# A change to a kernel

A Trainium2 kernel in Tile. Each change is traced through the code before it is run; then its result is given, and at the end why.

## The inputs

From the reference program:

~~~python
D_MODEL = 1024
BATCH = 1
SEQ = 256
DEPTH = 2
DEC_BATCH = 1
DEC_SEQ = 512
PAST_LEN = 128
M_HEADS = 4
M_QK_DIM = 256
M_V_DIM = 256
M_CHUNK = 128
M_IN = 2 * M_HEADS * M_QK_DIM + 2 * M_HEADS * M_V_DIM + 4 * M_HEADS
A_HEADS = 16
A_KV_HEADS = 4
A_GROUP = A_HEADS // A_KV_HEADS
A_HEAD_DIM = 64
WINDOW = 128
A_BLOCK = 128
A_SPAN = A_BLOCK + 2 * WINDOW
A_IN = A_HEADS * A_HEAD_DIM + 2 * A_KV_HEADS * A_HEAD_DIM
NUM_BUCKETS = 32
MAX_DISTANCE = 128
D_FF = 2816
CONV_WIDTH = 3
EPS = 1e-6
N_MIXERS = 2
N_MLSTM_LAYERS = (DEPTH + 1) // 2
N_ATTN_LAYERS = DEPTH // 2
kernel_name = 'hybrid_mlstm_swa_convffn_encoder'
_drawn_inputs = setup_inputs
def setup_inputs(seed: int = 0) -> dict:
    key = jax.random.key(seed)
    ks = jax.random.split(key, 24)
    nrm = lambda k, shape, s: jax.random.normal(k, shape, jnp.float32) * s
    d = D_MODEL
    ig_bias = nrm(ks[6], (N_MLSTM_LAYERS, 2, 1, M_HEADS), 0.1)
    f_bias = 3.0 + 3.0 * jax.random.uniform(ks[7], (N_MLSTM_LAYERS, 2, 1, M_HEADS), jnp.float32)
    b_gate = jnp.concatenate([ig_bias, f_bias], axis=2).reshape(N_MLSTM_LAYERS, 4 * M_HEADS)
    return {
        'x_prompt': nrm(ks[0], (BATCH, SEQ, d), 1.0),
        'x_sample': nrm(ks[1], (DEC_BATCH, DEC_SEQ, d), 1.0),
        'c_prompt': nrm(ks[2], (BATCH, d), 1.0),
        'c_sample': nrm(ks[3], (DEC_BATCH, d), 1.0),
        'adaln_w': nrm(ks[4], (DEPTH, d, 6 * d), 0.5 * d ** -0.5),
        'adaln_b': nrm(ks[5], (DEPTH, 6 * d), 0.02),
        'norm_g': 1.0 + nrm(ks[8], (DEPTH, 2, d), 0.05),
        'mlstm_w_in': nrm(ks[9], (N_MLSTM_LAYERS, d, M_IN), d ** -0.5),
        'mlstm_b_gate': b_gate,
        'mlstm_head_g': 1.0 + nrm(ks[10], (N_MLSTM_LAYERS, M_HEADS, M_V_DIM), 0.05),
        'mlstm_w_out': nrm(ks[11], (N_MLSTM_LAYERS, M_HEADS * M_V_DIM, d), (M_HEADS * M_V_DIM) ** -0.5),
        'attn_w_in': nrm(ks[12], (N_ATTN_LAYERS, d, A_IN), d ** -0.5),
        'attn_sink': nrm(ks[13], (N_ATTN_LAYERS, A_HEADS), 0.5),
        'attn_w_out': nrm(ks[14], (N_ATTN_LAYERS, A_HEADS * A_HEAD_DIM, d), (A_HEADS * A_HEAD_DIM) ** -0.5),
        'rel_bias': nrm(ks[15], (NUM_BUCKETS, A_HEADS), 0.5),
        'ffn_w_up': nrm(ks[16], (DEPTH, d, 2 * D_FF), d ** -0.5),
        'ffn_conv_w': nrm(ks[17], (DEPTH, CONV_WIDTH, 2 * D_FF), CONV_WIDTH ** -0.5),
        'ffn_conv_b': nrm(ks[18], (DEPTH, 2 * D_FF), 0.02),
        'ffn_w_down': nrm(ks[19], (DEPTH, D_FF, d), D_FF ** -0.5),
        'final_g': 1.0 + nrm(ks[20], (d,), 0.05),
    }
def setup_inputs(seed=0):
    import zlib
    import numpy as np
    out = dict(_drawn_inputs(seed))
    spreads = {}
    factors = {'mlstm_head_g': 6.641, 'attn_sink': 40.988, 'rel_bias': 2.807, 'ffn_conv_b': 7.192}
    for name, (base, spread) in spreads.items():
        noise = np.random.default_rng([zlib.crc32(name.encode()), seed]).standard_normal(out[name].shape)
        drawn = base * np.exp(spread * noise) if base else spread * noise
        out[name] = __import__('jax').numpy.asarray(drawn.astype(out[name].dtype))
    for name, factor in factors.items():
        out[name] = (out[name] * factor).astype(out[name].dtype)
    return out
~~~

## The kernel

This version passes the check below. Parts that the changes do not touch are left out, as marked.

~~~python
from contextlib import ExitStack, contextmanager
import numpy as np
import concourse.bacc as bacc
import concourse.bass as bass
import concourse.tile as tile
from concourse import mybir
from concourse.bass_utils import run_bass_kernel_spmd
F32 = mybir.dt.float32
R = mybir.dt.float32r
AF = mybir.ActivationFunctionType
ALU = mybir.AluOpType
P = 128
D = 1024
KC = D // P
T = 768
SEQS = ((256, 768), (0, 256))
SAMPLE, PROMPT = (256, 768, 0), (0, 256, 1)
RANGES = ((256, 512, 0), (512, 768, 0), PROMPT)
H = T // 2
HALVES = ((0, H, None), (H, T, None))
GAP = 4
TG = T + GAP
DEPTH = 2
FF = 2816
FC = FF // P
NPART = FC // 2
EPS = 1e-6
LAG = 3
GROUP = 3
HELD = float("inf")
BIG = 1.0e30
WINDOW = 128
NG = 0
AB = NG + 32
CW = AB + 96
CB = CW + 264
HG = CB + 88
FG = HG + 8
SK = FG + 8
BG = SK + 16
CT = BG + 2
NCST = CT + 16
ID = 0
MF = ID + P
MB = MF + P
OH = MB + P
NKC = OH + 512
U_MIN = 0
U_MOUT = 16
U_AIN = 20
U_AOUT = 26
U_FFN = 30
N_UNITS = U_FFN + DEPTH * NPART * 3
PAIRED = (0, 4, 1, 5, 2, 6, 3, 7)
def col(t):
    return t + (GAP if t >= 256 else 0)
def pieces(c0, c1):
    return [(max(c0, s0), min(c1, s1), q) for q, (s0, s1) in enumerate(SEQS) if max(c0, s0) < min(c1, s1)]
class Norm:
    def __init__(self, net, xt, rng, apply, on_pe=2, last=False, adds=None):
        self.net, self.xt, self.rng, self.apply = net, xt, rng, apply
        self.adds = adds or net.nc.gpsimd
        self.n = rng[1] - rng[0]
        self.sums = []
        self.on_pe = on_pe
        self.last = last
    def x(self, c):
        return self.xt[c // 4][:, c % 4, self.rng[0] : self.rng[1]]
    def square(self, c):
        net = self.net
        sq = net.tmp([P, self.n])
        net.nc.scalar.activation(sq, self.x(c), AF.Square)
        self.sums.append(sq)
        if 2 <= len(self.sums) and self.count < KC - self.on_pe:
            acc = self.sums[0]
            self.adds.tensor_tensor(acc, acc, self.sums.pop(), ALU.add)
        self.count += 1
    count = 0
    def stages(self):
        net, nc = self.net, self.net.nc
        yield 0.0
        nb = self.n // P
        pm = net.pa()
        for b in range(nb):
            for i, sq in enumerate(self.sums):
                net.mm(pm[:, 2 * b : 2 * b + 2], sq[:, b * P : (b + 1) * P], net.inv, i == 0, i == len(self.sums) - 1)
        r = net.nt.tile([P, nb], F32, tag="nr", name=net.nm("nr"), bufs=3)
        mean = pm[:, : 2 * nb].rearrange("p (b s) -> p b s", s=2)[:, :, 0]
        if self.last:
            nc.scalar.activation(r, mean, AF.Copy, bias=EPS)
        else:
            nc.vector.tensor_scalar(r, mean, EPS, None, ALU.add)
        nc.gpsimd.tensor_tensor(r, r, net.mhalf[:, :nb], ALU.pow)
        yield 2.0
        pr = net.pa()[:, : self.n]
        for b in range(nb):
            net.mm(pr[:, b * P : (b + 1) * P], r[:, b : b + 1].to_broadcast([P, P]), net.ident, True, True)
        yield from self.apply(self.x, pr, self.rng)
    def run(self):
        for c in range(KC):
            self.square(c)
        for _ in self.stages():
            pass
class Net:
    def __init__(self, tc, ctx, io):
        self.tc, self.nc, self.io = tc, tc.nc, io
        pool = lambda n, **k: ctx.enter_context(tc.tile_pool(name=n, bufs=1, **k))
# ... lines 108 to 115 left out
        self.n = 0
        self.fill = iter(())
        self.pend = []
    def start(self, rng, gen):
        self.pend.append([next(gen), rng, gen])
    def tick(self, us):
        for p in list(self.pend):
            if p[0] is not HELD:
                p[0] -= us
            if p[0] <= 0:
                p[0] = next(p[2], None)
                if p[0] is None:
                    self.pend.remove(p)
    def advance(self, rng, until=None):
        for p in list(self.pend):
            while p[1] == rng and p[0] != until:
                p[0] = next(p[2], None)
                if p[0] is None:
                    self.pend.remove(p)
                if until is None:
                    break
    def take(self, rng):
        (p,) = [p for p in self.pend if p[1] == rng]
        self.pend.remove(p)
        return p[2]
    def ready(self, rng):
        for p in list(self.pend):
            if p[1][0] < rng[1] and rng[0] < p[1][1]:
                for _ in p[2]:
                    pass
                self.pend.remove(p)
    def nm(self, s):
        self.n += 1
        return f"{s}_{self.n}"
    @contextmanager
    def banks(self, fixed):
        with self.tc.tile_pool(name="ps", bufs=1, space=bass.MemoryType.PSUM) as self.pb:
            self.bank = [self.pb.tile([P, 512], F32, name=self.nm("ps")) for _ in range(4)] if fixed else None
            yield
    def ps(self):
        if self.bank is None:
            return self.pb.tile([P, 512], F32, tag="ps", name=self.nm("ps"), bufs=4)
        self.turn += 1
        return self.bank[self.turn % 4]
    def pa(self):
        return self.psp.tile([P, 512], F32, tag="pa", name=self.nm("pa"), bufs=4)
    def slab(self, shape, dt=F32):
        return self.big.tile(shape, dt, tag="slab", name=self.nm("slab"), bufs=6)
    def tmp(self, shape, dt=F32):
        return self.nt.tile(shape, dt, tag="nt", name=self.nm("nt"), bufs=8)
    def cst(self, col, n=1):
        return self.cstt[:, col : col + n]
    def mm(self, out, lhsT, rhs, start, stop):
        self.nc.tensor.matmul(out, lhsT, rhs, start=start, stop=stop)
    def fp_copy_split(self, hi, lo, src, scale=None):
        nc = self.nc
        if scale is None:
            nc.scalar.copy(hi, src)
            return nc.vector.tensor_tensor(lo, src, hi.bitcast(F32), ALU.subtract)
        else:
            nc.scalar.activation(hi, src, AF.Copy, scale=scale)
            return nc.vector.scalar_tensor_tensor(lo, src, scale, hi.bitcast(F32), ALU.mult, ALU.subtract)
    def raw(self, src):
        t = self.stg.tile([P, 1024], F32, tag="raw", name=self.nm("raw"), bufs=5)
        self.nc.sync.dma_start(t, src)
        return t
    def load(self, u, h):
        return self.raw(self.io["w"][u, :, h * 1024 : (h + 1) * 1024])
    def split(self, src):
        hi = self.stg.tile([P, 1024], R, tag="whi", name=self.nm("whi"), bufs=3)
        lo = self.stg.tile([P, 1024], R, tag="wlo", name=self.nm("wlo"), bufs=3)
        self.fp_copy_split(hi, lo, src)
        return hi, lo
    def halves(self, u):
        for h in range(2):
            yield h, self.split(self.load(u, h))
    def step(self, gen, n=1):
        for _ in range(n):
            next(gen, None)
    def gemmT(self, w, q, act=None):
        for o in self.gemmT_steps(w, q, act):
            pass
        self.tick((5.2, 2.6)[q])
        return o
    def gemmT_steps(self, w, q, act=None):
        s0, s1 = SEQS[q]
        wh, wl = (t.rearrange("p (k m) -> p k m", k=KC) for t in w)
        ps = self.ps()
        o = ps[:, : s1 - s0]
        for k in range(KC):
            if act is None:
                ah, al = self.hh[:, k, s0:s1], self.hl[:, k, s0:s1]
            else:
                ah, al = act(k, s0, s1)
            self.mm(o, wh[:, k], ah, k == 0, False)
            self.mm(o, wh[:, k], al, False, False)
            self.mm(o, wl[:, k], ah, False, k == KC - 1)
            yield o
    def window(self, items):
        bank = {}
        for rng in RANGES:
# ... lines 217 to 219 left out
            for i, (w, consume) in enumerate(items):
                if (i, q) not in bank:
                    bank[i, q] = self.pa() if q else self.ps()
                wh, wl = (t.rearrange("p (k m) -> p k m", k=KC) for t in w)
                o = bank[i, q][:, c0 - s0 : c1 - s0]
# ... lines 225 to 230 left out
                if c1 == s1:
                    consume(q, bank[i, q][:, : s1 - s0])
    def gemmN(self, u, evac):
        ws = []
        for _, (hi, lo) in self.halves(u):
            ws.append((hi.rearrange("p (k m) -> p k m", k=4), lo.rearrange("p (k m) -> p k m", k=4)))
        for t in range(T // P):
            ps = self.ps()
            o = ps[:, :256]
            for k in range(KC):
                wh, wl = ws[k // 4]
                ah, al = self.hh[:, k, t * P : (t + 1) * P], self.hl[:, k, t * P : (t + 1) * P]
                self.mm(o, ah, wh[:, k % 4], k == 0, False)
                self.mm(o, al, wh[:, k % 4], False, False)
                self.mm(o, ah, wl[:, k % 4], False, k == KC - 1)
            evac(t, o)
    def setup(self):
        nc, io, cp = self.nc, self.io, self.cp
        self.cstt = cp.tile([P, NCST], F32, name="cstt")
        nc.sync.dma_start(self.cstt, io["cst"])
        self.kct = cp.tile([P, 3 * P], F32, name="kct")
        nc.sync.dma_start(self.kct[:, :P], io["kc"][:, :P])
        self.ident = self.kct[:, ID : ID + P]
        self.ones = cp.tile([P, P], F32, name="ones")
        nc.vector.memset(self.ones, 1.0)
        self.inv = cp.tile([P, 2], F32, name="inv")
        nc.vector.memset(self.inv, 1.0 / D)
        self.mhalf = cp.tile([P, 8], F32, name="mhalf")
        nc.vector.memset(self.mhalf, -0.5)
        self.silc = cp.tile([P, KC, 32], F32, name="silc")
# ... lines 261 to 264 left out
        self.mod = [cp.tile([P, 48, 2], F32, name=f"mod{l}") for l in range(DEPTH)]
        self.gain = [[cp.tile([P, KC, 2], F32, name=f"gain{l}{i}") for i in range(2)] for l in range(DEPTH)]
        self.zh = self.hp.tile([P, 4, 4, H], R, name="zh")
        self.zl = self.hp.tile([P, 4, 4, H], R, name="zl")
        flat = lambda z: z.rearrange("p a b c -> p (a b c)").rearrange("p (k t) -> p k t", k=KC)
        self.hh, self.hl = flat(self.zh), flat(self.zl)
    def load_x(self, src, ranges=RANGES, xt=None):
        xt = xt or [self.slab([P, 4, T]) for _ in range(2)]
        for c0, c1, _ in ranges:
            for i in range(2):
                self.nc.sync.dma_start(xt[i][:, :, c0:c1], src[:, 4 * i : 4 * i + 4, c0:c1])
        return xt
    def save_x(self, xt, dst, rng):
        c0, c1, _ = rng
        for i in range(2):
            self.nc.sync.dma_start(dst[:, 4 * i : 4 * i + 4, c0:c1], xt[i][:, :, c0:c1])
    def adaln(self, l, th):
        nc = self.nc
        hold = None
        def fetch(i):
            nonlocal hold
            k, h = divmod(i, 2)
            c0 = th * 2048 + h * 1024
            src = self.io["adaln_w"][l, k * P : (k + 1) * P, c0 : c0 + 1024]
            if k < 2:
                return self.raw(src)
            z = (i - 4) % 3
            if z == 0:
                hold = self.slab([P, 3, 1024])
            nc.sync.dma_start(hold[:, z], src)
            return hold[:, z]
        ps = self.ps()
        for i in range(2 * KC):
            k, h = divmod(i, 2)
            cur = fetch(i)
            for g in range(2):
# ... lines 301 to 303 left out
                )
            if i < 2 * KC - 1 and h:
                yield
        sb = self.stg.tile([P, 2, 256], F32, tag="raw", name=self.nm("sb"), bufs=5)
        sb = [sb[:, z] for z in range(2)]
# ... lines 309 to 320 left out
        if th == 0:
            for s in range(2):
# ... lines 323 to 329 left out
                )
        yield
    def adaln_g(self, l, grp):
        nc = self.nc
# ... lines 334 to 336 left out
        part = fetch(0)
        yield
        ps = self.ps()
        for k in range(KC):
# ... lines 341 to 348 left out
            if k < KC - 1:
                yield
        sb = self.stg.tile([P, 2, P], F32, tag="raw", name=self.nm("sb"), bufs=5)
        nc.vector.tensor_copy(sb[:, 0], ps[:, :P])
# ... lines 353 to 362 left out
        if i is not None:
            for s in range(2):
# ... lines 365 to 367 left out
                )
        yield
    def adaln_v(self, l, pool):
        nc = self.nc
# ... lines 372 to 376 left out
        raw = fetch(*rows[0])
        yield
        for grp, k in rows:
            if k == 0:
                acc = pool.tile([P, 2, 1024], F32, tag="ada", name=self.nm("ada"), bufs=1)
# ... lines 382 to 384 left out
            for s in range(2):
                w = self.silc[:, k, s : s + 1]
                if k == 0:
                    nc.vector.tensor_scalar(acc[:, s], row, w, None, ALU.mult)
                else:
                    stt(acc[:, s], row, w, acc[:, s], ALU.mult, ALU.add)
            if k < KC - 1:
                yield
                continue
            ps = self.ps()
# ... lines 395 to 398 left out
            sb = self.stg.tile([P, 2, 256], F32, tag="raw", name=self.nm("sb"), bufs=5)
# ... lines 400 to 413 left out
            if i is not None:
                for s in range(2):
# ... lines 416 to 418 left out
                    )
            yield
    def modulated(self, l, i):
        nc = self.nc
        def apply(x, pr, rng):
            c0, c1, q = rng
            for c in range(KC):
                t = self.tmp([P, c1 - c0])
                sh = self.mod[l][:, 24 * i + c, q : q + 1]
                nc.vector.scalar_tensor_tensor(t, x(c), self.gain[l][i][:, c, q : q + 1], pr, ALU.mult, ALU.mult)
                hi, lo = self.hh[:, c, c0:c1], self.hl[:, c, c0:c1]
                nc.scalar.activation(hi, t, AF.Identity, bias=sh)
                nc.vector.scalar_tensor_tensor(lo, t, sh, hi.bitcast(F32), ALU.add, ALU.subtract)
            return ()
        return apply
    def scaled(self, x, pr, rng):
        for c in range(KC):
            self.nc.vector.tensor_tensor(x(c), x(c), pr, ALU.mult)
        return ()
    def modulate(self, xt, rng, l, i):
        c0, c1, q = rng
        for c in range(KC):
            x = xt[c // 4][:, c % 4, c0:c1]
            self.nc.vector.tensor_scalar(
                x, x, self.gain[l][i][:, c, q : q + 1], self.mod[l][:, 24 * i + c, q : q + 1], ALU.mult, ALU.add
            )
            self.fp_copy_split(self.hh[:, c, c0:c1], self.hl[:, c, c0:c1], x)
    def output(self, x, pr, rng):
# ... lines 447 to 449 left out
        for c in range(KC):
            if c in (2, 5, 7):
                nc.scalar.activation(x(c), x(c), AF.Copy, scale=self.cst(FG + c))
                nc.gpsimd.tensor_tensor(x(c), x(c), side, ALU.mult)
            else:
                nc.vector.scalar_tensor_tensor(x(c), x(c), self.cst(FG + c), pr, ALU.mult, ALU.mult)
            self.nc.sync.dma_start(self.io["y"][:, c, rng[0] : rng[1]], x(c))
            if c % 2:
                yield 1.3
    def resid(self, xt, o, l, gc, c, rng):
        c0, c1, q = rng
        x = xt[c // 4][:, c % 4, c0:c1]
        self.nc.vector.scalar_tensor_tensor(x, o, self.mod[l][:, gc + c, q : q + 1], x, ALU.mult, ALU.add)
    def out_proj(self, u0, act, xt, l, apply):
        def tiles():
            kept = []
            for u in range(4):
                for h, w in self.halves(u0 + u):
                    kept.append(w)
                    yield 0, 2 * u + h, w
            for c in (5, 6, 7):
                yield 1, c, kept[c]
            yield 1, 4, self.split(self.load(u0 + 2, 0))
            for u in range(2):
                for h, w in self.halves(u0 + u):
                    yield 1, 2 * u + h, w
        norms = [Norm(self, xt, half, apply, last=True, adds=self.nc.vector) for half in HALVES]
        self.turn = 1
        for i, (z, c, w) in enumerate(tiles()):
            if i in (KC, 2 * KC - 1):
                yield
            c0, c1, _ = HALVES[z]
            o = self.ps()[:, : c1 - c0]
# ... lines 483 to 489 left out
    def product(self, o, w, act, c0, c1):
        wh, wl = (t.rearrange("p (k m) -> p k m", k=KC) for t in w)
        for k in range(KC):
            if act is None:
                ah, al = self.hh[:, k, c0:c1], self.hl[:, k, c0:c1]
            else:
                ah, al = act(k, c0, c1)
            self.mm(o, wh[:, k], ah, k == 0, False)
            self.mm(o, wh[:, k], al, False, False)
            self.mm(o, wl[:, k], ah, False, k == KC - 1)
    def mlstm(self, pool, gw, xt):
        nc, io = self.nc, self.io
        T6 = T // P
        G = 36
        A = self.slab([P, 4, T])
        B = self.slab([P, 4, T])
# ... lines 506 to 508 left out
        def gates(q, o):
            s0, s1 = SEQS[q]
            nc.scalar.activation(gi[:, s0:s1], o[0:G], AF.Identity, bias=self.cstt[0:G, BG : BG + 1])
            nc.scalar.activation(gf[:, s0:s1], o[64 : 64 + G], AF.Identity, bias=self.cstt[0:G, BG + 1 : BG + 2])
        def keep(t, i, c):
            def evac(q, o):
                s0, s1 = SEQS[q]
                self.fp_copy_split(t[:, 0, c, s0:s1], t[:, 1, c, s0:s1], o, (1.0 / 16.0, None)[i])
            return evac
        qt0 = self.slab([P, 2, 2, T], R)
        ws = [(gw, gates)] + [(w, keep(qt0, 0, c)) for c, w in self.halves(U_MIN)]
        self.load_x(io["x"], RANGES[2:], xt)
        nc.sync.dma_start(self.kct[:, P:], io["kc"][:, P : 3 * P])
# ... lines 522 to 524 left out
        self.start(PROMPT, norm.stages())
        self.window(ws)
        nc.scalar.preload_act_table_set("natural_log_exp_and_others")
        nc.scalar.activation(ex, gf, AF.Abs)
        nc.scalar.activation(ex, ex, AF.Exp, scale=-1.0)
        nc.scalar.activation(ex, ex, AF.Ln, bias=self.ones[0:G, 0:1])
        nc.vector.tensor_scalar(lf, gf, 0.0, None, ALU.min)
        nc.vector.tensor_tensor(lf, lf, ex, ALU.subtract)
        scan = nc.vector.tensor_tensor_scan
# ... lines 534 to 542 left out
        md = self.dp.tile([G, T], F32, name="mrows")
        nc.sync.dma_start(md, M)
        aT = pool.tile([P, T6, G], F32, name="aT")
        eT = pool.tile([P, T6, G], F32, name="eT")
        def columns(src, dst):
            pt = self.pa()[:, : T6 * G]
            for t in range(T6):
                nc.tensor.transpose(pt[:, t * G : (t + 1) * G], src[:, t * P : (t + 1) * P], self.ident[0:G, 0:G])
            nc.vector.tensor_copy(dst, pt.rearrange("p (t g) -> p t g", g=G))
        hsT = [self.slab([P, 4, T]) for _ in range(2)]
        for h in range(4):
# ... lines 554 to 565 left out
            for i in range(2):
                if h == 0 and i == 0:
                    qk.append(qt0)
                    continue
                t = self.slab([P, 2, 2, T], R)
                for c, w in self.halves(U_MIN + 3 * h + i):
                    for q in range(2):
                        keep(t, i, c)(q, self.gemmT(w, q))
                        if h and (q <= c or h > 1):
                            self.step(self.fill)
                    if h:
                        self.step(self.fillp)
                qk.append(t)
            qt, kt = qk
            def values():
                v = self.slab([P, 2, T6, 258], R)
                nc.vector.memset(v[:, 0, :, 256:258].bitcast(F32), 1.0)
                nc.vector.memset(v[:, 1, :, 256:258].bitcast(F32), 0.0)
                def evac(t, o):
                    self.fp_copy_split(v[:, 0, t, :256], v[:, 1, t, :256], o)
                    if t % 2 == 0:
                        self.step(self.fill)
                    elif h:
                        self.step(self.fillp)
                self.gemmN(U_MIN + 3 * h + 2, evac)
                return v
            if h == 0:
                v = values()
                columns(a, aT)
            pts = {}
            for q, (s0, s1) in enumerate(SEQS):
                n = (s1 - s0) // P
                for j in range(n):
                    kj = s0 // P + j
                    ks = slice(kj * P, (kj + 1) * P)
                    S = self.pa()[:, : s1 - s0]
# ... lines 602 to 605 left out
                    w = (n + 1) * P
                    nb = (j + 1) * P
                    E = pool.tile([P, 640], F32, tag="E", name=self.nm("E"), bufs=2)
                    ab = aT[:, kj, 32 + h : 33 + h]
                    af = aT[:, kj, h : h + 1]
                    act = nc.scalar.activation
                    if j:
                        act(E[:, : j * P], mb[:, 1, s0 : s0 + j * P], AF.Exp, bias=ab, scale=-1.0)
                    act(E[:, j * P : nb], mb[:, 3, ks], AF.Exp, bias=ab, scale=-1.0)
                    act(E[:, nb : nb + P], mb[:, 2, ks], AF.Exp, bias=af, scale=-1.0)
                    if j < n - 1:
                        act(E[:, nb + P : w], mb[:, 0, (kj + 1) * P : s1], AF.Exp, bias=af, scale=-1.0)
                    nc.vector.tensor_tensor(E[:, :nb], S[:, :nb], E[:, :nb], ALU.mult)
                    nc.vector.tensor_tensor(E[:, nb:w], S[:, j * P :], E[:, nb:w], ALU.mult)
                    if q == 0:
                        t = [pool.tile([P, 640], R, tag="PT", name=self.nm("PT"), bufs=8) for _ in range(2)]
                        self.fp_copy_split(t[0][:, :w], t[1][:, :w], E[:, :w])
                        pts[q, j, 0] = [x[:, nb:w] for x in t]
                        pts[q, j, 1] = [x[:, :nb] for x in t]
                    else:
                        for d, cols in ((0, slice(nb, w)), (1, slice(0, nb))):
                            m = cols.stop - cols.start
                            pts[q, j, d] = [self.tmp([P, m], R) for _ in range(2)]
                            self.fp_copy_split(*pts[q, j, d], E[:, cols])
            if h:
                v = values()
            if h == 0:
                nc.vector.tensor_tensor(F, F, M, ALU.add)
                nc.scalar.activation(F, F, AF.Exp, scale=-1.0)
                columns(F, eT)
            ss = pool.tile([P, T6], F32, tag="ss", name=self.nm("ss"), bufs=2)
            for q, (s0, s1) in enumerate(SEQS):
# ... lines 638 to 640 left out
                for i in range(n):
                    ti = s0 // P + i
                    hs = pool.tile([P, 256], F32, tag="hs", name=self.nm("hs"), bufs=4)
                    hq.append(hs)
                    dn = pool.tile([P, 2], F32, tag="dn", name=self.nm("dn"), bufs=4)
                    out = []
                    for d in range(2):
                        o = self.pa()[:, :258]
                        js = range(0, i + 1) if d == 0 else range(i, n)
                        for j in js:
                            ph, pl = pts[q, j, d]
                            c0 = (i - j) * P if d == 0 else i * P
                            tj = s0 // P + j
                            self.mm(o, ph[:, c0 : c0 + P], v[:, 0, tj], j == js[0], False)
# ... lines 655 to 663 left out
                    sq = pool.tile([P, 256], F32, tag="sq", name=self.nm("sq"), bufs=1)
# ... lines 665 to 682 left out
        for u in range(4):
            for c, w in self.halves(U_MIN + 12 + u):
                ch = 2 * u + c
                for q, (s0, s1) in enumerate(SEQS):
                    o = self.gemmT(w, q)
                    self.step(self.fill)
                    sg = pool.tile([P, s1 - s0], F32, tag="E", name=self.nm("sg"), bufs=2)
                    nc.scalar.activation(sg, o, AF.Sigmoid)
# ... lines 691 to 693 left out
    def swa(self, pool):
        nc, io = self.nc, self.io
        oh = pool.tile([33, 512], F32, tag="t", name="oh", bufs=4)
        nc.sync.dma_start(oh, io["kc"][0:33, OH : OH + 512])
        rb = pool.tile([33, 16], F32, name="rb")
        nc.vector.memset(rb[32:33], 1.0)
        nc.sync.dma_start(rb[0:32], io["rel_bias"])
        def halves2(o, hh, ll, p0):
            src = o[p0 : p0 + 64]
            for b in (p0, 64 - p0):
                nc.scalar.copy(hh[b : b + 64], src)
            for b in (p0, 64 - p0):
                nc.vector.tensor_tensor(ll[b : b + 64], src, hh[p0 : p0 + 64].bitcast(F32), ALU.subtract)
        kk = [self.slab([P, 2, 2, T], R) for _ in range(2)]
        def keys(c):
            def evac(q, o):
                s0, s1 = SEQS[q]
                for e in range(2):
                    halves2(o, kk[c][:, e, 0, s0:s1], kk[c][:, e, 1, s0:s1], 64 * e)
            return evac
        qts = [None] * 4
        def queries(u, c):
            if c == 0:
                qts[u] = self.slab([P, 4, T], R)
            qt = qts[u]
            def evac(q, o):
                s0, s1 = SEQS[q]
                for e in range(2):
                    src = o[64 * e : 64 * e + 64]
                    hi = qt[64 * e : 64 * e + 64, 2 * c + e, s0:s1]
                    lo = qt[64 - 64 * e : 128 - 64 * e, 2 * c + e, s0:s1]
                    nc.scalar.activation(hi, src, AF.Copy, scale=0.125)
                    nc.vector.scalar_tensor_tensor(lo, src, 0.125, hi.bitcast(F32), ALU.mult, ALU.subtract)
            return evac
        items = [(w, keys(c)) for c, w in self.halves(U_AIN)]
        rest = self.halves(U_AIN + 2)
        items.append((next(rest)[1], queries(0, 0)))
        self.window(items)
        pb = self.pa()[0:16]
        self.mm(pb, rb, oh, True, True)
        bs = pool.tile([16, 512], F32, tag="t", name="bs", bufs=4)
        nc.scalar.copy(bs, pb)
        bd = self.dp.tile([16, 512], F32, name="brow")
        nc.sync.dma_start(bd, bs)
        v = pool.tile([P, T // P, 256], F32, name="vn")
        self.gemmN(U_AIN + 1, lambda t, o: nc.scalar.copy(v[:, t], o))
        _, w = next(rest)
        evac = queries(0, 1)
        for q in range(2):
            evac(q, self.gemmT(w, q))
        att = [self.slab([P, 4, T]) for _ in range(2)]
        def project(u):
            for c, w in self.halves(U_AIN + 2 + u):
                evac = queries(u, c)
                for q in range(2):
                    for o in self.gemmT_steps(w, q):
                        yield
                    evac(q, o)
        def pack(c):
            for s0, s1 in SEQS:
                self.fp_copy_split(self.hh[:, c, s0:s1], self.hl[:, c, s0:s1], att[c // 4][:, c % 4, s0:s1])
        class Block:
            pass
        blocks = []
        for j in range(8):
            for q, (s0, s1) in enumerate(SEQS):
                n = (s1 - s0) // P
                for i in range(n):
                    b = Block()
                    b.j, b.q, b.i, b.n, b.s0, b.s1 = j, q, i, n, s0, s1
                    b.lo = max(0, i - 1)
                    b.nk = min(n - 1, i + 1) - b.lo + 1
                    b.K = b.nk * P
                    blocks.append(b)
        bias = {}
        po = {}
        def scores(b):
            j, kv = b.j, b.j // 2
            if j not in bias:
                bias[j] = []
                for e in range(2):
                    bt = pool.tile([P, 384], F32, tag="bt", name=self.nm("bt"), bufs=3)
                    row = bd[2 * j + e : 2 * j + e + 1]
                    nc.sync.dma_start(
                        bt, bass.AP(tensor=row.tensor, offset=row.offset, ap=[[1, P], [1, 384]])
                    )
                    bias[j].append(bt)
            co = (b.lo - b.i + 1) * P
            k0 = b.s0 + b.lo * P
            q0 = b.s0 + b.i * P
            K = b.K
            b.t = t = pool.tile([P, 2, 384], F32, tag="t", name=self.nm("t"), bufs=4)
            st = pool.tile([P, 8], F32, tag="st", name=self.nm("st"), bufs=6)
            rm, mx, sm, rd = (st[:, 2 * z : 2 * z + 2] for z in range(4))
            for e in range(2):
                S = self.pa()[:, :K]
                qb = qts[j // 2][:, 2 * (j % 2) + e, q0 : q0 + P]
                for z in range(2):
                    self.mm(S, qb, kk[kv // 2][:, kv % 2, z, k0 : k0 + K], z == 0, z == 1)
                nc.vector.tensor_tensor_reduce(
                    out=t[:, e, :K], in0=S, in1=bias[j][e][:, 384 - co - K : 384 - co][:, ::-1], op0=ALU.add, op1=ALU.max,
                    scale=1.0, scalar=-BIG, accum_out=rm[:, e : e + 1],
                )
            sk = self.cst(SK + 2 * j, 2)
            nc.vector.tensor_tensor(mx, rm, sk, ALU.max)
            nc.vector.tensor_tensor(rd, sk, mx, ALU.subtract)
            nc.vector.tensor_scalar(mx, mx, -1.0, None, ALU.mult)
            for e in range(2):
                nc.scalar.activation(
                    t[:, e, :K], t[:, e, :K], AF.Exp, bias=mx[:, e : e + 1], accum_out=sm[:, e : e + 1]
                )
            nc.scalar.activation(rd, rd, AF.Exp)
            nc.vector.tensor_tensor(rd, rd, sm, ALU.add)
            nc.vector.reciprocal(rd, rd)
            for e in range(2):
                nc.gpsimd.tensor_scalar(t[:, e, :K], t[:, e, :K], rd[:, e : e + 1], 1.0, ALU.mult, ALU.mult)
        def flip(b):
            b.pt = pool.tile([P, 2, 384], F32, tag="pt", name=self.nm("pt"), bufs=5)
            for e in range(2):
                pp = self.pa()[:, : b.K]
                for kb in range(b.nk):
                    ks = slice(kb * P, (kb + 1) * P)
                    nc.tensor.transpose(pp[:, ks], b.t[:, e, ks], self.ident)
                if e:
                    nc.vector.tensor_copy(b.pt[:, e, : b.K], pp)
                else:
                    nc.scalar.copy(b.pt[:, e, : b.K], pp)
        def values(b):
            j, kv = b.j, b.j // 2
            if b.i == 0:
                po[j, b.q] = self.ps()
            o = po[j, b.q]
            for kb in range(b.nk):
                for e in range(2):
                    self.mm(
                        o[64 * e : 64 * e + 64, b.i * P : (b.i + 1) * P],
                        v[:, b.s0 // P + b.lo + kb, kv * 64 : (kv + 1) * 64],
                        b.pt[:, e, kb * P : (kb + 1) * P],
                        kb == 0,
                        kb == b.nk - 1,
                    )
            if b.i == b.n - 1:
                nc.scalar.copy(att[j // 4][:, j % 4, b.s0 : b.s1], o[:, : b.s1 - b.s0])
        fill = iter(())
        nb = len(blocks)
        packed = 0
        for x in range(nb + LAG + 1):
            if x < nb:
                if x % 12 == 0:
                    for _ in fill:
                        pass
                    u = x // 12 + 1
                    fill = project(u) if u < 4 else iter(())
                scores(blocks[x])
            for _ in range(3):
                next(fill, None)
            if LAG <= x < nb + LAG:
                flip(blocks[x - LAG])
            if x > LAG and (x - LAG) % GROUP == 0:
                for b in blocks[x - LAG - GROUP : x - LAG]:
                    values(b)
                if x >= 36 and b.i == b.n - 1 and b.q == 1:
                    while packed <= b.j:
                        pack(packed)
                        packed += 1
        return None
    B11, B21, T2, T3, T1, T4, B22 = range(7)
    def quarter(self, i):
        y = lambda z: z.rearrange("p j k t -> p (j k) t")
        if i < 2:
            return [[y(z)[:, 4 * i + k] for k in range(4)] for z in (self.yh, self.yl)]
        if i < 6:
            return [[y(z)[:, 4 * i - 8 + k] for k in range(4)] for z in (self.zh, self.zl)]
        return self.b22
    def combined(self, l, i, pool):
        nc = self.nc
        one = lambda dt: pool.tile([P, H], dt, tag="bq", name=self.nm("bq"), bufs=8)
        full = {}
        def put(j, k, src):
            hi, lo = self.quarter(j)
            return self.fp_copy_split(hi[k], lo[k], src)
        def modulate(b, c, x, pr, rng):
            c0, c1, _ = rng
            for p0, p1, q in pieces(c0, c1):
                s = slice(p0 - c0, p1 - c0)
                sh = self.mod[l][:, 24 * i + c, q : q + 1]
                nc.vector.scalar_tensor_tensor(
                    b[:, s], x(c)[:, s], self.gain[l][i][:, c, q : q + 1], pr[:, s], ALU.mult, ALU.mult
                )
                nc.scalar.activation(b[:, s], b[:, s], AF.Identity, bias=sh)
        def apply(x, pr, rng):
            if rng[0] == 0:
                for c in range(KC):
                    full[c] = one(F32)
                    modulate(full[c], c, x, pr, rng)
                    put((self.B11, self.B21)[c // 4], c % 4, full[c])
                return
            (_, _, q), = pieces(*rng[:2])
            held = self.slab([P, KC, H])
            stt = nc.vector.scalar_tensor_tensor
            sh = lambda c: self.mod[l][:, 24 * i + c, q : q + 1]
            dsh = pool.tile([P, 4], F32, name="dsh")
            nc.vector.tensor_tensor(
                dsh, self.mod[l][:, 24 * i + 4 : 24 * i + 8, q], self.mod[l][:, 24 * i : 24 * i + 4, q], ALU.subtract
            )
            def scale(c):
                stt(held[:, c], x(c), self.gain[l][i][:, c, q : q + 1], pr, ALU.mult, ALU.mult)
            late = []
            def put_late(j, k, src):
                hi, lo = self.quarter(j)
                nc.scalar.copy(hi[k], src)
                flush()
                late.append((lo[k], src, hi[k].bitcast(F32)))
            def flush():
                while late:
                    nc.vector.tensor_tensor(*late.pop(), ALU.subtract)
            for k in range(4):
                scale(k)
                stt(full[k], held[:, k], sh(k), full[k], ALU.add, ALU.subtract)
                put_late(self.T1, k, full[k])
                yield HELD
            scale(4)
            flush()
            for k in range(1, 4):
                scale(4 + k)
            yield HELD
            for k in range(4):
                stt(full[k], held[:, 4 + k], sh(4 + k), full[k], ALU.add, ALU.subtract)
                put_late(self.T2, k, full[k])
                yield HELD
            for k in range(4):
                nc.vector.tensor_tensor(full[4 + k], full[4 + k], full[k], ALU.subtract)
                put_late(self.T4, k, full[4 + k])
                yield HELD
            self.b22 = [[one(R) for _ in range(4)] for _ in range(2)]
            for k in range(4):
# ... lines 930 to 932 left out
                stt(lo, held[:, 4 + k], sh(4 + k), hi.bitcast(F32), ALU.add, ALU.subtract)
            yield HELD
            for k in range(4):
                stt(held[:, k], held[:, 4 + k], dsh[:, k : k + 1], held[:, k], ALU.add, ALU.subtract)
                put_late(self.T3, k, held[:, k])
                yield HELD
            flush()
            yield HELD
        return apply
    def quarters(self, o, w, j, start):
        hi, lo = self.quarter(j)
        wh, wl = (t.rearrange("p (k m) -> p k m", k=4) for t in w)
        mm = self.nc.tensor.matmul
        for k in range(4):
            mm(o, wh[:, k], hi[k], start=start and k == 0, stop=False, skip_group_check=True)
            mm(o, wh[:, k], lo[k], start=False, stop=False, skip_group_check=True)
            mm(o, wl[:, k], hi[k], start=False, stop=k == 3, skip_group_check=True)
        self.tick(2.1)
    def evict(self, r, o):
        for p0, p1, _ in pieces(0, H):
            self.nc.scalar.copy(r[:, col(p0) : col(p0) + p1 - p0], o[:, p0:p1])
    def outset(self, o, w, r1):
        part = lambda i: [t[:, 512 * i : 512 * (i + 1)] for t in w]
        self.quarters(o, part(0), self.B11, True)
        self.nc.scalar.copy(r1[:, col(H) :], o)
        yield
        self.quarters(o, part(1), self.B21, False)
        self.evict(r1, o)
    def pair(self, pool, u, bank, rows, rest=False):
# ... lines 962 to 966 left out
        tt(q[2], q[2], q[3], ALU.add)
        if not rest:
            wa = self.split(ra)
        tt(q[0], q[2], q[0], ALU.subtract)
        tt(q[1], q[1], q[0], ALU.subtract)
        s1h, s1l = (pool.tile([P, 512], R, tag=t, name=self.nm(t), bufs=1) for t in ("s1h", "s1l"))
        part = lambda w, i: [t[:, 512 * i : 512 * (i + 1)] for t in w]
        fork = r1[:, col(H) :]
        if not rest:
            fork = a = bank(0)
            self.quarters(a, part(wa, 0), self.B11, True)
# ... lines 978 to 984 left out
        def fifth():
            self.quarters(e, (s1h, s1l), self.T1, True)
            nc.scalar.copy(p5, e)
        if not rest:
            fifth()
        self.quarters(b, part(wc, 0), self.T2, False)
        d = bank(3)
        nc.scalar.copy(d, b)
        if rest:
            fifth()
        else:
            self.quarters(a, part(wa, 1), self.B21, False)
            self.evict(r1, a)
# ... lines 998 to 1005 left out
    def prepare(self, u0, l):
# ... lines 1007 to 1014 left out
        self.fp_copy_split(*wa, self.load(u0 + 1, 0))
        for i in range(0 if l else 2):
            self.fp_copy_split(*ahead[i], self.load(u0 + 3 + i, 0))
        return wa, ahead, spare
    def head(self, u0, last_tile, pool, urows, mark, early):
        nc = self.nc
        part = lambda w, i: [t[:, 512 * i : 512 * (i + 1)] for t in w]
        wa2, ahead, spare = early
        done = spare is None
        spare = spare or self.slab([P, 3072], R)
        s1 = [
            [pool.tile([P, 512], R, tag=t, name=self.nm(t), bufs=1) for t in ("s1h", "s1l")],
# ... lines 1027 to 1031 left out
        ra[1], rb[1] = (self.load(u0 + 1, h) for h in range(2))
        ah = [None if done else self.load(u0 + 3 + i, 0) for i in range(2)]
        q = [[t[:, 512 * i : 512 * (i + 1)] for t in ab for i in range(2)] for ab in zip(ra, rb)]
        wa, wc, wb = [None, wa2], [None] * 2, [None] * 2
# ... lines 1036 to 1039 left out
        def sums(i):
            tt = nc.vector.tensor_tensor
            s2, s4, s1_, a22 = q[i]
            tt(s1_, s1_, a22, ALU.add)
            nc.scalar.copy(s1[i][0], s1_)
            tt(s2, s1_, s2, ALU.subtract)
            tt(s4, s4, s2, ALU.subtract)
            tt(s1[i][1], s1_, s1[i][0].bitcast(F32), ALU.subtract)
            tt(s1_, a22, s2, ALU.subtract)
        def split(src, to=None):
            hi, lo = to or (self.stg.tile([P, 1024], R, tag=t, name=self.nm(t), bufs=3) for t in ("whi", "wlo"))
            nc.scalar.copy(hi, src)
            return (hi, lo), lambda: nc.vector.tensor_tensor(lo, src, hi.bitcast(F32), ALU.subtract)
# ... lines 1053 to 1057 left out
        for _ in last_tile:
            pass
        norm = self.take(HALVES[1])
        step = lambda n=1: [next(norm, None) for _ in range(n)]
        if not done:
            self.fp_copy_split(*ahead[0], ah[0])
        first = self.outset(fixed(0), wa[0], rows[0][0])
        next(first)
        step()
        sums(1)
        wc[1] = self.split(ra[1])
        next(first, None)
        step()
        pa = lambda: self.pa()[:, :H]
        second = self.outset(pa(), wa[1], rows[1][0])
        next(second)
        step()
        third = self.outset(pa(), ahead[0], urows[1][:, 0])
        next(third)
        step()
        if not done:
            self.fp_copy_split(*ahead[1], ah[1])
        next(second, None)
        step()
        next(third, None)
        fourth = self.outset(pa(), ahead[1], urows[1][:, 2])
        next(fourth)
        fork = lambda i: nc.scalar.copy(banks[i][1], rows[i][0][:, col(H) :])
        fork(0)
# ... lines 1087 to 1090 left out
        step()
        next(fourth, None)
        step()
        banks.append([pa() for _ in range(3)])
# ... lines 1095 to 1131 left out
    def ffn(self, l, xt, pool, last_tile, apply, keep=None):
        nc = self.nc
        u0 = U_FFN + l * NPART * 3
        early = self.prepare(u0, l)
        next(last_tile)
        urows = [self.slab([P, 4, TG]) for _ in range(2)]
        for urow in urows:
            nc.gpsimd.memset(urow[:, :, 256 : 256 + GAP], 0.0)
        behind = []
        def conv(u, y, ch):
            cb = self.cst(CB + l * 44 + ch)
            w = lambda tap: self.cst(CW + (l * 44 + ch) * 3 + tap)
            nc.scalar.activation(y, u, AF.Identity, bias=cb, scale=w(1))
            stt = nc.vector.scalar_tensor_tensor
            stt(y[:, 1:], u[:, :-1], w(0), y[:, 1:], ALU.mult, ALU.add)
            stt(y[:, :-1], u[:, 1:], w(2), y[:, :-1], ALU.mult, ALU.add)
        def up(p):
            urow = urows[0] if p == 0 else urows[1]
            fixed = lambda i: self.bank[i][:, :H]
            if p == 0:
                eng = mybir.EngineType
                self.ready(HALVES[0])
                with self.tc.manual_schedule(engines={eng.PE, eng.Activation, eng.DVE}):
                    behind[:] = self.head(u0, last_tile, pool, urows, mark, early)
            for i in range(2):
                if p:
                    rows = [urow[:, 2 * i + j] for j in range(2)]
                    with ExitStack() as order:
                        for ins in behind[2 * i :] if p == 1 else ():
                            order.enter_context(self.tc.issue_after(ins))
                        self.pair(pool, u0 + 3 * p + i, fixed, rows, rest=p == 1)
                if i == 0:
                    yrow = self.slab([P, 4, TG])
                    g = self.slab([P, 2, 2, TG], R)
                for j in range(2):
                    y = yrow[:, 2 * i + j]
                    conv(urow[:, 2 * i + j], y, i * FC + 2 * p + j)
                    if i == 0:
                        nc.scalar.activation(y, y, AF.Silu)
                    else:
                        nc.gpsimd.tensor_tensor(y, y, yrow[:, j], ALU.mult)
                        self.fp_copy_split(g[:, 0, j], g[:, 1, j], y)
            return g
        def mark(t):
            hi, _ = self.quarter(self.B11)
            self.mm(t, hi[0][:, :P], hi[0], True, True)
        def down(p, g):
            ws = (w for _, w in self.halves(u0 + 3 * p + 2))
            chunk = lambda w, i: [t[:, 512 * i : 512 * (i + 1)] for t in w]
            def tile(w, c, rng):
                s0, s1, _ = rng
                o = self.pa()[:, : s1 - s0]
                cs = slice(c % 4 * P, (c % 4 + 1) * P)
                for i in range(2):
                    wh, wl = chunk(w, i)
                    gh, gl = (g[:, z, i, col(s0) : col(s0) + s1 - s0] for z in range(2))
                    self.mm(o, wh[:, cs], gh, i == 0, False)
                    self.mm(o, wh[:, cs], gl, False, False)
                    self.mm(o, wl[:, cs], gh, False, i == 1)
                self.resid(xt, o, l, 40, c, rng)
            if p < NPART - 1:
                for h, w in enumerate(ws):
                    for rng in SAMPLE, PROMPT:
                        for c in range(4 * h, 4 * h + 4):
                            tile(w, c, rng)
                return
            ws = list(ws)
            for rng in RANGES:
                norm = Norm(self, xt, rng, apply, last=keep is None and rng is RANGES[-1], adds=None if keep is not None else nc.vector)
                for c in range(KC):
                    tile(ws[c // 4], c, rng)
                    norm.square(c)
                    if keep is not None or rng is not RANGES[-1] or c < 3:
# ... lines 1205 to 1215 left out
    def run(self):
        tc = self.tc
        self.setup()
        with self.banks(False), tc.tile_pool(name="mlstm", bufs=1) as pool:
            act = self.first(pool)
        xs = self.dp.tile([P, KC, T], F32, name="xs")
        for l in range(DEPTH):
            if l == 1:
                with self.banks(False), tc.tile_pool(name="swa", bufs=1) as pool:
                    act = self.swa(pool)
            with self.banks(True), tc.tile_pool(name="ffn", bufs=1) as pool:
                self.yh = pool.tile([P, 2, 4, H], R, name="yh")
                self.yl = pool.tile([P, 2, 4, H], R, name="yl")
# ... lines 1229 to 1250 left out
        def chain(*gens):
            for g in gens:
                yield from g
        self.fillp = chain(*(self.adaln_g(0, grp) for grp in range(2, 6)))
        self.fill = self.adaln_v(1, pool)
        act = self.mlstm(pool, gates, xt)
        for _ in chain(self.fillp, self.fill):
            pass
        return act
def _colpack(a):
    a = a.reshape(a.shape[:-1] + (-1, P))
    return np.moveaxis(a, -1, 0).reshape(P, -1)
def _unit_T(w):
    return w.reshape(KC, P, 2, P).transpose(1, 2, 0, 3).reshape(P, 2048)
def _unit_N(w):
    return w.reshape(KC, P, 256).transpose(1, 0, 2).reshape(P, 2048)
def _unit_D(w):
    return w.reshape(2, P, 2, 512).transpose(1, 2, 0, 3).reshape(P, 2048)
def _buckets():
    out = np.zeros(511, np.int64)
    edges = [8, 12, 16, 23, 32, 46, 64, 91]
    for i in range(511):
        rel = i - 255
        n = abs(rel)
        b = n if n < 8 else 7 + sum(n >= e for e in edges)
        out[i] = b + (16 if rel > 0 else 0)
    return out
def _shape_constants():
    kc = np.zeros((P, NKC), np.float32)
    kc[:, ID : ID + P] = np.eye(P, dtype=np.float32)
    s = np.arange(P)[:, None]
    t = np.arange(P)[None, :]
    kc[:, MF : MF + P] = np.where(s > t, BIG, 0.0)
    kc[:, MB : MB + P] = np.where(s < t, BIG, 0.0)
    b = _buckets()
    kc[b, OH + 510 - np.arange(511)] = 1.0
    rel = 255 - np.arange(511)
    kc[32, OH : OH + 511] = np.where(np.abs(rel) > WINDOW, -BIG, 0.0)
    return kc
# ... lines 1290 to 1341 left out
def build(arr):
    from contextlib import ExitStack
    nc = bacc.Bacc("TRN2", target_bir_lowering=False, num_devices=1, dynamic_dma_scratch_size=1024)
    io = {
        n: nc.dram_tensor(f"in_{n}_dram", a.shape, mybir.dt.from_np(a.dtype), kind="ExternalInput").ap()
        for n, a in arr.items()
    }
    io["y"] = nc.dram_tensor("out_0_dram", (P, KC, T), F32, kind="ExternalOutput").ap()
    with tile.TileContext(nc, schedule_with_timeline_sim=True) as tc, ExitStack() as ctx:
        Net(tc, ctx, io).run()
    return nc
def kernel(**inputs):
    arr = _pack({n: np.asarray(a) for n, a in inputs.items()})
    nc = build(arr)
    r = run_bass_kernel_spmd(nc, [{f"in_{n}_dram": a for n, a in arr.items()}], core_ids=[0])
    y = r.results[0]["out_0_dram"].transpose(1, 0, 2).reshape(D, T).T
    return (
        np.ascontiguousarray(y[0:256]).reshape(1, 256, D),
        np.ascontiguousarray(y[256:768]).reshape(1, 512, D),
    )
~~~

## The check

Each version is built for the chip and then run in the instruction-level simulator with its race detector on. The run must end, and the outputs must be finite and agree with the reference within bounds. A version can fail by a data race, a semaphore race, a deadlock, NaN or inf, wrong values, a read of memory that it has not written, or a refusal by the build. The simulator fills memory that was never written with NaN and refuses most reads of bytes that still belong to an earlier tile. Tile gives a tile its slot at its first write; tiles of one tag take their slots in the order in which the code first writes them, while other ready work may be reordered; a deadlock over slots is found when the kernel is built.

## Change 1, to the kernel above

~~~diff
--- before.py
+++ after.py
@@ -27,6 +27,7 @@
 EPS = 1e-6
 LAG = 3
 GROUP = 3
+AHEAD = 6
 HELD = float("inf")
 BIG = 1.0e30
 WINDOW = 128
@@ -737,14 +738,18 @@
         nc.sync.dma_start(bd, bs)
         v = pool.tile([P, T // P, 256], F32, name="vn")
         self.gemmN(U_AIN + 1, lambda t, o: nc.scalar.copy(v[:, t], o))
-        _, w = next(rest)
-        evac = queries(0, 1)
-        for q in range(2):
-            evac(q, self.gemmT(w, q))
         att = [self.slab([P, 4, T]) for _ in range(2)]
-        def project(u):
-            for c, w in self.halves(U_AIN + 2 + u):
-                evac = queries(u, c)
+        def weights():
+            yield next(rest)[1]
+            for u in range(1, 4):
+                for _, w in self.halves(U_AIN + 2 + u):
+                    yield w
+        def project():
+            ws = weights()
+            nxt = next(ws)
+            for j in range(1, 8):
+                w, nxt = nxt, next(ws, None)
+                evac = queries(j // 2, j % 2)
                 for q in range(2):
                     for o in self.gemmT_steps(w, q):
                         yield
@@ -834,28 +839,27 @@
                     )
             if b.i == b.n - 1:
                 nc.scalar.copy(att[j // 4][:, j % 4, b.s0 : b.s1], o[:, : b.s1 - b.s0])
-        fill = iter(())
+        fill = project()
         nb = len(blocks)
-        packed = 0
-        for x in range(nb + LAG + 1):
-            if x < nb:
-                if x % 12 == 0:
-                    for _ in fill:
-                        pass
-                    u = x // 12 + 1
-                    fill = project(u) if u < 4 else iter(())
-                scores(blocks[x])
-            for _ in range(3):
-                next(fill, None)
-            if LAG <= x < nb + LAG:
-                flip(blocks[x - LAG])
-            if x > LAG and (x - LAG) % GROUP == 0:
-                for b in blocks[x - LAG - GROUP : x - LAG]:
-                    values(b)
-                if x >= 36 and b.i == b.n - 1 and b.q == 1:
-                    while packed <= b.j:
-                        pack(packed)
-                        packed += 1
+        packed = done = 0
+        with self.tc.manual_schedule(engines={mybir.EngineType.PE}):
+            for x in range(nb + LAG + 1):
+                while done < min(112, AHEAD + (x + 1) * (112 - AHEAD) // 40):
+                    next(fill, None)
+                    done += 1
+                if x < nb:
+                    scores(blocks[x])
+                if LAG <= x < nb + LAG:
+                    flip(blocks[x - LAG])
+                if x > LAG and (x - LAG) % GROUP == 0:
+                    for b in blocks[x - LAG - GROUP : x - LAG]:
+                        values(b)
+                    if x >= 36 and b.i == b.n - 1 and b.q == 1:
+                        while packed <= b.j:
+                            pack(packed)
+                            packed += 1
+        for _ in fill:
+            pass
         return None
     B11, B21, T2, T3, T1, T4, B22 = range(7)
     def quarter(self, i):
~~~

### Trace

1. The diff, hunk by hunk.
 - Constant `AHEAD = 6`, a plain Python number.
 - Before the loop: the eager `queries(0, 1)` projection is removed. `project(u)` becomes a single `project()` over j = 1..7, fed by `weights()` one tile ahead. It touches tags "raw", "whi", "wlo", PSUM tag "ps", and slabs `qts[0..3]`.
 - Loop: the refill at `x % 12 == 0`, with its full drain, and the three `next(fill, None)` per trip are removed. A paced `while done < min(112, ...)` now runs ahead of `scores`. The loop sits in `manual_schedule` for the PE, and `for _ in fill: pass` follows it.

2. Weight order. `weights()` first yields `next(rest)[1]`, the second half of unit U_AIN+2, which the removed code used for `queries(0, 1)`. It then yields both halves of U_AIN+3, +4 and +5. That makes 7 tiles for j = 1..7, and `queries(j // 2, j % 2)` gives (0,1),(1,0),(1,1),(2,0),(2,1),(3,0),(3,1). `if c == 0: qts[u] = self.slab(...)` runs for u = 1, 2, 3 at j = 2, 4, 6, and `qts[0]` was made before the window. Weights and targets match.

3. Does the lookahead exhaust "whi"/"wlo"? `w, nxt = nxt, next(ws, None)` keeps two pairs alive out of bufs=3. The third pair in rotation belongs to tile j-1, whose matmuls were all emitted before tile j+1 is split. For the first trip the earlier holders are the window's pairs and `gemmN`'s two, and all of their readers come earlier in the code. Closed by `bufs=3`.

4. What does one `next(fill)` do? `gemmT_steps` yields after each k, so it yields 8 times per call. `project` re-yields each one, and `evac(q, o)` runs only when the generator is resumed after the eighth yield. The nth `next` therefore issues the nth group of three matmuls, and an evac belongs to the `next` that follows its eighth group. There are 7·2·8 = 112 yields. The evac of (j, q=0) runs in call 16(j-1)+9, and that of (j, q=1) in call 16(j-1)+17.

5. What does the pace give? The limit is 6 + (x+1)·106//40, capped at 112.
 - x=0: 6 + 2 = 8.
 - x=6: 6 + 18 = 24.
 - x=10: 6 + 29 = 35.
 - x=36: 6 + 98 = 104.
 - x=39: 6 + 106 = 112.
 - From x=40 to x=51 the cap holds `done` at 112, so no further `next` runs inside the loop.

6. Does each `scores` come after its query evac? Blocks run six per j: four with q=0, then two with q=1. Block x has j = x//6, and its q=1 blocks sit at 6j+4 and 6j+5.
 - j=0 comes from the window.
 - j=1, q=0 at x=6 needs call 9, and 24 have run. q=1 at x=10 needs call 17, and 35 have run.
 - j=4, q=0 at x=24 needs call 57; 6 + 66 = 72 have run. q=1 at x=28 needs call 65; 6 + 76 = 82 have run.
 - j=6, q=0 at x=36 needs call 89, and 104 have run. q=1 at x=40 needs call 97, and 112 have run.
 - j=7, q=0 at x=42 needs call 105, and 112 have run.
 - j=7, q=1 at x=46 needs call 16·6+17 = 113, and 112 have run.
 The last is one call short.

7. Could call 113 run somewhere before x=46? The only resumers of `fill` are the `while` line, capped by `min(112, ...)`, and `for _ in fill: pass`, which is indented outside the `with` and after the `for x` loop. So `evac(1, o)` for j=7 is emitted after all `scores`. The old loop drained the whole generator at x=36, evacs included; that drain is the removed `for _ in fill: pass` under `x % 12 == 0`.

8. What do blocks 46 and 47 read? There j=7, q=1, s0=0. `qb = qts[j // 2][:, 2 * (j % 2) + e, q0 : q0 + P]` is `qts[3][:, 2 + e, 0:128]` and then `[:, 2 + e, 128:256]`. Writers of `qts[3]` emitted by then are j=6 (rows 0 and 1, both sequences) and j=7, q=0 (rows 2 and 3, columns 256:768). Rows 2 and 3, columns 0:256 have no writer. Tile derives dependencies from code order, so the late evac becomes a write after the read, and no edge makes the matmul wait for it.

9. What lies in those bytes? Slab first writes: `kk[0]`, `kk[1]` and `qts[0]` in the window, `qts[1]` at call 25 (x=7), `att[0]` with block 3 at x=9, `qts[2]` at call 57 (x=19). With bufs=6 the pool is then full. `qts[3]` is first written at call 89 (x=31) and takes a freed slot: `qts[0]`, last read by block 11, is free, and `qts[1]`, last read by block 23, may be too. The unwritten rows hold an older tile's bytes there, and the simulator refuses such a read. All six slots are already used, so the region is not fresh.

10. Could the build stop first over slots? `att[1]` is first written with block 27 at x=33, and takes the slot of whichever of `qts[0]`, `qts[1]` is left; both have their last readers earlier on the PE. No cycle over "slab".

11. Tag "ps", bufs=4, with the PE in code order. The bank of (7, q=1) opens at call 105 (x=37: 6 + 100 = 106) and its evac is emitted last. Later openings are `po[5,1]` (x=39), `po[6,0]` (x=42), `po[6,1]` (x=45), `po[7,0]` (x=48) and `po[7,1]` (x=51). If a slot has to come from the held bank at x=48, its evac needs only its own matmuls and the reads of `qts[3]` by blocks 46 and 47, which precede x=48 on the PE. The evac runs on ScalarE and VectorE, outside the manual set. No cycle.

12. `pack` overwrites `self.hh`, which the projections read. The first pack is at x=39, after block 35 (j=5, q=1, i=1). The `while` at the top of that trip has already reached 112, so all projection matmuls precede it in code. Closed by the order of `while` ahead of `pack`.

13. Other PE neighbours. `flip` at x reads `b.t` from x-3, with tag "t" at bufs=4. `values` reads `b.pt` from at most three flipped blocks, with "pt" at bufs=5. Both spans are as before, and each producer precedes its consumer in PE order. Operands keep their engines: float32r queries in SBUF, scores in PSUM.

14. Weighing. Steps 4 to 8 give one fault that depends only on Python counts, so it holds on every schedule: blocks 46 and 47 multiply query columns whose evac comes after the loop. By step 9 those bytes belong to an earlier slab. The forecast is a refused read of bytes not written under this tile; NaN or wrong values would be a weaker form of the same fault.

Verdict before the run: it reads memory that it has not written, or goes out of bounds (chance of passing: 3 in 100).

### Result

The version read memory that it had not written, or went out of bounds.

~~~text
RuntimeError: Attempt to read data for sbuf tensor slab_1590_11663 (id: 1085) accessed memory that's potentially conflicting with
  - slab_1319_9893 (line 164, 
~~~

## Trying a fix

Step 7 found it: call 113 never runs in the loop. The message, which is cut, fits step 9: `slab_1590_11663` is likely `qts[3]`, over bytes of the older `slab_1319_9893`. The cap `min(112, ...)` must be 113, so that the last evac precedes `scores(blocks[46])`.

~~~diff
--- before.py
+++ after.py
@@ -845,5 +845,5 @@
         with self.tc.manual_schedule(engines={mybir.EngineType.PE}):
             for x in range(nb + LAG + 1):
-                while done < min(112, AHEAD + (x + 1) * (112 - AHEAD) // 40):
+                while done < min(113, AHEAD + (x + 1) * (112 - AHEAD) // 40):
                     next(fill, None)
                     done += 1
~~~

The pace gives 112 at x=39 and 114 at x=40, so call 113 runs at the top of trip 40, six trips before block 46 reads those columns. It issues only the evac and ends the generator, so the pack at x=39 stays safe and the final drain is empty. Earlier calls keep their places. The remaining risk is a slot deadlock or a race that the refused read hid, and steps 10 to 13 make either unlikely. Chance of passing: 90 in 100.

The patched version passed the check.

The run confirms that the check passes once call 113 falls inside the loop; the patched version was not run on a chip. It does not show which slabs the refused read involved. The patch cures the fault: the last evac now precedes `scores` for blocks 46 and 47. It gives up neither the weight lookahead nor the pace, and the drain after the loop stays with nothing to resume.

## Why change 1 failed

The deciding rule is the check's own: most reads of bytes that still belong to an earlier tile are refused, and this matmul's read is one of them. Before the change, three `next(fill, None)` per trip from x=24 made 33 calls by x=34, and `project(3)` has 32 yields, so its last evac ran there; the drain at x=36 was only a backstop. On a chip the matmul would use the old slab's bytes and give wrong scores (from the code, not run).

The trace in hindsight. The forecast was right, by the real cause, and steps 4 to 7 decided it. Recounted: limits 8, 24, 35, 72, 82, 104, 106 and 112, and calls 9, 17, 57, 65, 89, 97, 105 and 113, all agree with the code. One side claim of step 7 does not: it says that the old loop drained the generator at x=36, evacs included, but the 33rd `next` of `project(3)`, at x=34, had already run its last evac. This does not touch the forecast. Step 9 names only `qts[0]` and `qts[1]` as old owners and leaves out `kk[0]`, whose last reader is block 23 too, since `kk[kv // 2]` is `kk[1]` from j=4 on. The message points to `qts[0]`: each call of `nm` adds one to the number in a name, and there are 271 such steps from `qts[0]` to `qts[3]`, which is 1590 - 1319. This count includes 11 calls of `nm` by the norm still pending from layer 0, which the left-out lines of `window` resume. Step 10 shares the slip, since it lets `att[1]` take only the slot of `qts[0]` or `qts[1]`; its finding of no cycle stands. The result bears out step 9's refused read, and settles steps 10 and 11: the build found no slot cycle. The patched version passed, so the first fault hid no second one that the check finds.

To carry over. When a generator is paced by a counted number of `next` calls, count the resumption that runs the code after the last yield, and check that it falls before the first reader of what that code writes.
